# A change to a kernel

A Trainium2 kernel in Tile. Each change is traced through the code before it is run; then its result is given, and at the end why.

## The inputs

From the reference program:

~~~python
D_MODEL = 1024
BATCH = 1
SEQ = 2048
DEPTH = 1
HEAD_DIM = 64
HEADS_PER_GROUP = 8
ATTN_GROUPS = ((128, 1), (512, 4), (2048, 16))
N_GROUPS = len(ATTN_GROUPS)
N_ATTN_HEADS = N_GROUPS * HEADS_PER_GROUP
ATTN_WIDTH = HEADS_PER_GROUP * HEAD_DIM
QKV_WIDTH = N_GROUPS * 3 * ATTN_WIDTH
BLOCK = 128
POOL_WINDOWS = (2, 4, 8, 16)
POOL_GROUPS = len(POOL_WINDOWS)
POOL_WIDTH = D_MODEL // 2
PGW = POOL_WIDTH // POOL_GROUPS
NUM_BUCKETS = 32
MAX_DISTANCE = 2048
EPS = 1e-6
SPLIT_SIZES = (QKV_WIDTH, ATTN_WIDTH, POOL_WIDTH, POOL_WIDTH, D_MODEL, D_MODEL)
SPLIT_POINTS = (QKV_WIDTH,
                QKV_WIDTH + ATTN_WIDTH,
                QKV_WIDTH + ATTN_WIDTH + POOL_WIDTH,
                QKV_WIDTH + ATTN_WIDTH + 2 * POOL_WIDTH,
                QKV_WIDTH + ATTN_WIDTH + 2 * POOL_WIDTH + D_MODEL)
IN_WIDTH = QKV_WIDTH + ATTN_WIDTH + 2 * POOL_WIDTH + 2 * D_MODEL
kernel_name = "hybrid_dilated_attn_pool_gated_block"
def setup_inputs(seed: int = 0) -> dict:
    key = jax.random.key(seed)
    ks = jax.random.split(key, 14)
    f32 = jnp.float32
    nrm = lambda k, shape, s: (jax.random.normal(k, shape, f32) * s).astype(f32)
    return {
        "x": nrm(ks[0], (BATCH, SEQ, D_MODEL), 1.0),
        "c": nrm(ks[1], (BATCH, D_MODEL), 1.0),
        "norm_g": 1.0 + nrm(ks[2], (DEPTH, D_MODEL), 0.05),
        "w_ada": nrm(ks[3], (DEPTH, D_MODEL, 3 * D_MODEL), 0.5 * D_MODEL ** -0.5),
        "b_ada": nrm(ks[4], (DEPTH, 3 * D_MODEL), 0.01),
        "w_in": nrm(ks[5], (DEPTH, D_MODEL, IN_WIDTH), D_MODEL ** -0.5),
        "pool_w": nrm(ks[6], (DEPTH, POOL_GROUPS, PGW, PGW), PGW ** -0.5),
        "pool_scale": 1.0 + nrm(ks[7], (DEPTH, POOL_WIDTH), 0.1),
        "w_attn_br": nrm(ks[8], (DEPTH, ATTN_WIDTH, D_MODEL), ATTN_WIDTH ** -0.5),
        "w_pool_br": nrm(ks[9], (DEPTH, POOL_WIDTH, D_MODEL), POOL_WIDTH ** -0.5),
        "w_out": nrm(ks[10], (DEPTH, D_MODEL, D_MODEL), D_MODEL ** -0.5),
        "rel_bias": nrm(ks[11], (NUM_BUCKETS, N_ATTN_HEADS), 0.5),
        "final_g": 1.0 + nrm(ks[12], (D_MODEL,), 0.05),
    }
def setup_inputs(seed=0):
    import zlib
    import numpy as np
    out = dict(_drawn_inputs(seed))
    spreads = {}
    factors = {'norm_g': 3.259, 'b_ada': 8.0}
    for name, (base, spread) in spreads.items():
        noise = np.random.default_rng([zlib.crc32(name.encode()), seed]).standard_normal(out[name].shape)
        drawn = base * np.exp(spread * noise) if base else spread * noise
        out[name] = __import__('jax').numpy.asarray(drawn.astype(out[name].dtype))
    for name, factor in factors.items():
        out[name] = (out[name] * factor).astype(out[name].dtype)
    return out
~~~

## The kernel

This version passes the check below.

~~~python
from contextlib import ExitStack
from itertools import chain, islice
import numpy as np
import concourse.bass as bass
import concourse.tile as tile
from concourse import mybir
from concourse.masks import make_identity
from concourse._compat import with_exitstack
F32 = mybir.dt.float32
F32R = mybir.dt.float32r
AF = mybir.ActivationFunctionType
ALU = mybir.AluOpType
AX = mybir.AxisListType
PSUM = bass.MemoryType.PSUM
DRAM = bass.MemoryType.DRAM
P = 128
S = 2048
D = 1024
HALF = 1024
KC = D // P
NH = 8
EPS = 1e-6
NEG = -1e30
OFF_Z, OFF_U, OFF_ZP, OFF_GA, OFF_GP = 4608, 5120, 5632, 6144, 7168
WINS = (2, 4, 8, 16)
STEP = (1, 4, 8)
NHIST = (1, 4, 8)
GORDER = (1, 2, 0)
PAD = 16
FW = 383
RW = 132
NBIG = 34
def buckets():
    n = np.arange(S + 1)
    nf = np.maximum(n, 1).astype(np.float32)
    large = 16 + (np.log(nf / np.float32(16)) / np.float32(np.log(S / 16)) * np.float32(16)).astype(np.int32)
    return np.where(n < 16, n, np.minimum(large, 31))
def bucket_table():
    bucket = buckets()
    tab = np.zeros((33, 3, FW), np.float32)
    for g in range(3):
        for s in range(FW):
            e = 255 - s
            if 0 <= e <= (128, 128, 256)[g] and (g < 2 or e % 2 == 0):
                tab[bucket[e * STEP[g]], g, s] = 1.0
            else:
                tab[32, g, s] = NEG
    return tab
def prev_masks():
    k, q = np.arange(P)[:, None], np.arange(P)[None]
    return np.concatenate([k > q, (k + q) % 2 == 1], axis=1).astype(np.float32)
def stream():
    seq = []
    for hp in range(4):
        for g in GORDER:
            b = g * 1536 + hp * P
            seq += [("in", b + 512, "col"), ("in", b, "col"), ("in", b + 1024, "col")]
    seq += [("in", OFF_U + c * P, "col") for c in range(4)]
    seq += [("in", OFF_ZP + c * P, "col") for c in range(4)]
    for off, br in ((OFF_GP, "pbr"), (OFF_GA, "abr")):
        if br == "abr":
            seq += [("in", OFF_Z + c * P, "col") for c in range(4)]
        for u in range(4):
            seq += [("in", off + u * 256, "col"), (br, u * 256, "wide0"), ("in", off + u * 256 + P, "col")]
    seq += [("out", n * 256, k) for n in range(4) for k in ("wide0", "wide1")]
    return seq
def pack_weights(w):
    res = []
    for src, c0, kind in stream():
        a = w[src].reshape(-1, P, w[src].shape[1])
        if kind == "col":
            a = a[:, :, c0:c0 + P]
        else:
            k0 = 4 * int(kind[-1])
            a = a[k0:k0 + 4, :, c0:c0 + 256]
        res.append(a.transpose(1, 0, 2).reshape(P, 1024))
    return np.stack(res)
def tview(ap, g, t):
    if g == 0:
        return ap[:, t * P:(t + 1) * P]
    if g == 1:
        n, r = divmod(t, 4)
        return ap[:, 512 * n + r:512 * (n + 1):4]
    return ap[:, t::8]
def by_tile(ap, g):
    return ap if g == 0 else ap.rearrange("p (i r) -> p r i", r=STEP[g])
def kslot(g, t):
    if g == 1:
        n, r = divmod(t, 4)
        return r * 256 + n * P
    return t * P
def run(*gens):
    for g in gens:
        for _ in g:
            pass
def weave(main, n_main, side, n_side, skip=0):
    done = 0
    for i, _ in enumerate(main):
        while i >= skip and done < (i + 1 - skip) * n_side // (n_main - skip):
            done += 1
            next(side, None)
def mixed(main, side):
    for _ in main:
        next(side, None)
        yield
@with_exitstack
def block_kernel(ctx: ExitStack, tc: tile.TileContext, x, cols, b_gate, w_ada, wpk, pool_w, rel_bias, final_g, onehot,
                 cntw, prevs, out):
    nc = tc.nc
    const = ctx.enter_context(tc.tile_pool(name="const", bufs=1))
    big = ctx.enter_context(tc.tile_pool(name="big", bufs=NBIG))
    wp = ctx.enter_context(tc.tile_pool(name="wp", bufs=1))
    att = ctx.enter_context(tc.tile_pool(name="att", bufs=2))
    sm = ctx.enter_context(tc.tile_pool(name="sm", bufs=4))
    dram = ctx.enter_context(tc.tile_pool(name="dram", bufs=1, space=DRAM))
    ps_mm = ctx.enter_context(tc.tile_pool(name="ps_mm", bufs=2, space=PSUM))
    ps_qk = ctx.enter_context(tc.tile_pool(name="ps_qk", bufs=2, space=PSUM))
    ps_t = ctx.enter_context(tc.tile_pool(name="ps_t", bufs=1, space=PSUM))
    ps_o = ctx.enter_context(tc.tile_pool(name="ps_o", bufs=1, space=PSUM))
    et = mybir.EngineType
    start = ExitStack()
    start.enter_context(tc.manual_schedule(engines={et.PE, et.SP, et.DVE, et.Activation, et.Pool}))
    cnt = [0]
    pending_stores = []
    freed = []
    def store(dst, src, wait=4):
        pending_stores.append([wait, dst, src])
    def tick(n=1):
        for p in pending_stores:
            p[0] -= n
        freed[:] = [i - 1 for i in freed]
        while freed and freed[0] <= 0:
            freed.pop(0)
            fetch_part()
        while pending_stores and pending_stores[0][0] <= 0:
            _, dst, src = pending_stores.pop(0)
            nc.sync.dma_start(out=dst, in_=src)
    def b4(dtype=F32, name="b", n=HALF):
        cnt[0] += 1
        return big.tile([P, n], dtype, name=f"{name}{cnt[0]}", tag="b")
    def mm():
        return ps_mm.tile([P, HALF], F32, name="mm", tag="mm")
    def tp():
        return ps_t.tile([P, 512], F32, name="tp", tag="tp")
    seq = stream()
    n_blocks = len(seq)
    first_out = n_blocks - 8
    order = (list(range(n_blocks)) + list(range(first_out, n_blocks))) * 2
    raws, parts, state = {}, {}, {"raw": 0, "part": 0, "used": 0}
    def fetch_raw():
        i = state["raw"]
        if i < len(order):
            t = wp.tile([P, HALF], F32, name="wraw", tag="wraw", bufs=2)
            nc.sync.dma_start(out=t, in_=wpk[order[i]])
            raws[i] = t
            state["raw"] += 1
    def fetch_part(copy=nc.vector.tensor_copy):
        i = state["part"]
        if i >= 2 * len(order):
            return
        b, q = divmod(i, 2)
        raw = raws[b][:, q * 512:(q + 1) * 512]
        hi = wp.tile([P, 512], F32R, name="whi", tag="whi", bufs=6)
        lo = wp.tile([P, 512], F32R, name="wlo", tag="wlo", bufs=6)
        copy(out=hi, in_=raw)
        nc.gpsimd.tensor_tensor(out=lo, in0=raw, in1=hi.bitcast(F32), op=ALU.subtract)
        parts[i] = (hi, lo)
        state["part"] += 1
        if q == 1:
            del raws[b]
            fetch_raw()
    def take(kind):
        b = state["used"]
        state["used"] += 1
        assert seq[order[b]][2] == kind, (seq[order[b]], kind)
        n = P if kind == "col" else 256
        res = []
        for q in range(2):
            hi, lo = parts.pop(2 * b + q)
            res += [(hi[:, i:i + n], lo[:, i:i + n]) for i in range(0, 512, n)]
        return res
    def free():
        freed.append(2)
    def split(dst_hi, dst_lo, src, eng=nc.gpsimd):
        nc.scalar.copy(out=dst_hi, in_=src)
        eng.tensor_tensor(out=dst_lo, in0=src, in1=dst_hi.bitcast(F32), op=ALU.subtract)
    def mm3(ps, wparts, mparts, csl=slice(0, P), frees=True):
        nk = len(wparts)
        for k in range(nk):
            whi, wlo = wparts[k][0][:, csl], wparts[k][1][:, csl]
            mhi, mlo = mparts[k]
            for j, (w, m) in enumerate(((whi, mhi), (whi, mlo), (wlo, mhi))):
                for n in range(2):
                    nc.tensor.matmul(ps[:, n * 512:(n + 1) * 512], lhsT=w, rhs=m[:, n * 512:(n + 1) * 512],
                                     start=(k == 0 and j == 0), stop=(k == nk - 1 and j == 2))
            if frees and k in (nk // 2 - 1, nk - 1):
                free()
            tick()
            yield
    ident = const.tile([P, P], F32, name="ident")
    make_identity(nc, ident)
    ones = const.tile([P, P], F32, name="ones")
    nc.vector.memset(ones, 1.0)
    col = const.tile([P, 36], F32, name="col")
    nc.sync.dma_start(out=col, in_=cols)
    c_col, ng_col, bsh_col, bsc_col, psc_col = (col[:, a:b] for a, b in ((0, 8), (8, 16), (16, 24), (24, 32), (32, 36)))
    cw = const.tile([P, 4, 16], F32, name="cw")
    prevm = const.tile([P, 2, P], mybir.dt.bfloat16, name="prevm")
    mhalf = const.tile([P, 1], F32, name="mhalf")
    nc.vector.memset(mhalf, -0.5)
    def load_x(h, p, dst):
        nc.sync.dma_start(out=dst, in_=x[h * HALF + p * P:h * HALF + (p + 1) * P, :])
    def rstd(ssq, eng=nc.vector):
        ms = sm.tile([P, 1], F32, name="ms")
        eng.tensor_scalar(out=ms, in0=ssq, scalar1=1.0 / D, scalar2=EPS, op0=ALU.mult, op1=ALU.add)
        r = sm.tile([P, 1], F32, name="r")
        nc.gpsimd.tensor_tensor(out=r, in0=ms, in1=mhalf, op=ALU.pow)
        return r
    def new_x(h, p):
        xt = b4(name="x")
        load_x(h, p, xt)
        return xt
    def x_norm(xt):
        junk = att.tile([P, D], mybir.dt.bfloat16, name="junk", tag="l", bufs=3)
        ssq = sm.tile([P, 1], F32, name="ssq")
        nc.scalar.activation(out=junk, in_=xt, func=AF.Square, accum_out=ssq)
        r = rstd(ssq, nc.gpsimd)
        nc.vector.tensor_scalar(out=xt, in0=xt, scalar1=r, scalar2=None, op0=ALU.mult)
        return xt
    btab = dram.tile([3, NH, P, 256], F32, name="btab")
    fd = dram.tile([3, NH, FW], F32, name="fd")
    rb = const.tile([33, 24], F32, name="rb")
    nc.vector.memset(rb, 1.0)
    nc.sync.dma_start(out=rb[0:32, :], in_=rel_bias)
    oh = b4(name="oh")
    oh2 = b4(name="oh")
    nc.sync.dma_start(out=oh[0:33, :2 * FW], in_=onehot[:, :2 * FW])
    nc.sync.dma_start(out=oh2[0:33, :FW], in_=onehot[:, 2 * FW:])
    def offset_rows():
        for g in range(3):
            src = oh2[0:33, :FW] if g == 2 else oh[0:33, g * FW:(g + 1) * FW]
            ps = bank(g)
            nc.tensor.matmul(ps[0:NH, :FW], lhsT=rb[:, g * NH:(g + 1) * NH], rhs=src, start=True, stop=True)
            f = b4(name="fs")[:NH, :FW]
            nc.scalar.copy(out=f, in_=ps[0:NH, :FW])
            nc.sync.dma_start(out=fd[g], in_=f)
    def bias_tables():
        for g in GORDER:
            src = bass.AP(tensor=fd.tensor, offset=fd.offset + g * NH * FW + 127, ap=[[FW, NH], [-1, P], [1, 256]])
            nc.sync.dma_start(out=btab[g], in_=src)
    wav = w_ada.rearrange("(k p) n -> p k n", p=P)
    def bank(i):
        if i % 4 < 2:
            return ps_qk.tile([P, 512], F32, name="hp", tag="qk")
        return tp() if i % 4 == 2 else ps_o.tile([P, 512], F32, name="ops", tag="ops")
    def transposed_x(tiles, p0, hp_):
        n = len(tiles) * P
        for k in range(KC):
            ps = bank(k)
            for j, xt in enumerate(tiles):
                nc.tensor.transpose(ps[:, j * P:(j + 1) * P], xt[:, k * P:(k + 1) * P], ident)
            if len(hp_) == k:
                hp_.append((b4(F32R, "hhi"), b4(F32R, "hlo")))
            hi, lo = (t[:, p0 * P:p0 * P + n] for t in hp_[k])
            t = att.tile([P, 512], F32, name="hraw", tag="l", bufs=3)[:, :n]
            nc.scalar.activation(out=t, in_=ps[:, :n], func=AF.Identity, scale=gmul[:, k:k + 1],
                                 bias=shift_c[:, k:k + 1])
            nc.vector.tensor_copy(out=hi, in_=t)
            (nc.gpsimd if k % 2 else nc.vector).tensor_tensor(out=lo, in0=t, in1=hi.bitcast(F32), op=ALU.subtract)
            yield
    xT = [b4(name="xT") for _ in range(KC)]
    def raw_x(q, k):
        ps = bank(k)
        for j in range(4):
            nc.tensor.transpose(ps[:, j * P:(j + 1) * P], xs[4 * q + j][:, k * P:(k + 1) * P], ident)
        nc.scalar.copy(out=xT[k][:, q * 512:(q + 1) * 512], in_=ps)
    shift_c = const.tile([P, KC], F32, name="shift_c")
    scale_c = const.tile([P, KC], F32, name="scale_c")
    gmul = const.tile([P, KC], F32, name="gmul")
    hparts = []
    xs = [new_x(0, p) for p in range(8)]
    def ada_load(b):
        ts = []
        for q in range(4):
            t = b4(name="wada")
            for j in range(2):
                nc.sync.dma_start(out=t.rearrange("p (k j n) -> p k j n", j=2, n=256)[:, :, j, :],
                                  in_=wav[:, 2 * q:2 * q + 2, j * D + b * 256:j * D + b * 256 + 256])
            ts.append(t)
        return ts
    def ada_add(acc, t, k):
        if k == 0:
            nc.vector.tensor_scalar(out=acc, in0=t, scalar1=c_col[:, 0:1], scalar2=None, op0=ALU.mult)
        else:
            nc.vector.scalar_tensor_tensor(out=acc, in0=t, scalar=c_col[:, k:k + 1], in1=acc, op0=ALU.mult, op1=ALU.add)
    def ada_sum(ts, acc, ks):
        for k in ks:
            ada_add(acc, ts[k // 2][:, (k % 2) * 512:(k % 2) * 512 + 512], k)
    def ada_columns(b, acc):
        ps = bank(2 + b % 2)
        for i in range(4):
            nc.tensor.matmul(ps[:, i:i + 1], lhsT=acc[:, i * P:(i + 1) * P], rhs=ones[:, 0:1], start=(i == 0),
                             stop=(i == 3))
        bs = slice(2 * b, 2 * b + 2)
        nc.vector.tensor_tensor(out=scale_c[:, bs], in0=ps[:, 2:4], in1=bsc_col[:, bs], op=ALU.add)
        nc.vector.scalar_tensor_tensor(out=gmul[:, bs], in0=scale_c[:, bs], scalar=1.0, in1=ng_col[:, bs], op0=ALU.add,
                                       op1=ALU.mult)
        nc.vector.tensor_tensor(out=shift_c[:, bs], in0=ps[:, 0:2], in1=bsh_col[:, bs], op=ALU.add)
    def h_chunk(k, eng):
        t = xT[k]
        nc.scalar.activation(out=t, in_=t, func=AF.Identity, scale=gmul[:, k:k + 1], bias=shift_c[:, k:k + 1])
        hi, lo = b4(F32R, "hhi"), b4(F32R, "hlo")
        nc.scalar.copy(out=hi, in_=t)
        eng.tensor_tensor(out=lo, in0=t, in1=hi.bitcast(F32), op=ALU.subtract)
        hparts.append((hi, lo))
    def tile_constants():
        pm = b4(name="pm", n=2 * P)
        nc.sync.dma_start(out=pm, in_=prevs)
        nc.gpsimd.tensor_copy(out=prevm.rearrange("k m q -> k (m q)"), in_=pm)
    def next_h(hp_, tiles):
        for p in range(0, 8, 2):
            for i, _ in enumerate(transposed_x(tiles[p:p + 2], p, hp_)):
                if p and p < 6 and i in (3, 4):
                    x_norm(tiles[p + i - 1])
                yield
            if p < 4:
                tiles += [new_x(1, p + 4), new_x(1, p + 5)]
    kh = [[dram.tile([NHIST[g], P, 2, P], F32, name=f"kh{g}_{q}") for q in range(4)] for g in range(3)]
    vh = [[dram.tile([NHIST[g], P, P], F32, name=f"vh{g}_{q}") for q in range(4)] for g in range(3)]
    attn_d = [dram.tile([P, 4, HALF], F32, name=f"attn_d{h}") for h in range(2)]
    rows = [[dram.tile([HALF, 2, RW], F32, name=f"rows{h}_{q}") for q in range(4)] for h in range(2)]
    ucar = const.tile([P, 4, PAD], F32, name="ucar")
    gate_d = dram.tile([P, D], F32, name="gate_d")
    def first_unit(res):
        g = GORDER[0]
        blocks = [ada_load(0)]
        fetch_raw()
        fetch_raw()
        for b in range(1, 4):
            blocks.append(ada_load(b))
        accs = [b4(name="ada")[:, :512] for _ in range(4)]
        for p in range(6):
            x_norm(xs[p])
        for k in range(2):
            raw_x(0, k)
        x_norm(xs[6])
        ada_sum(blocks[0], accs[0], range(2))
        for k in range(2, 4):
            raw_x(0, k)
        x_norm(xs[7])
        for k in range(4, 8):
            raw_x(0, k)
        offset_rows()
        ada_sum(blocks[0], accs[0], range(2, 8))
        for k in range(8):
            raw_x(1, k)
        ada_columns(0, accs[0])
        for _ in range(6):
            fetch_part()
        ada_sum(blocks[1], accs[1], range(2))
        wts = [take("col") for _ in range(3)]
        kp, qp = mm(), mm()
        vp = [ps_qk.tile([P, 512], F32, name="vp", tag="qk") for _ in range(2)]
        dsts = [[kp[:, :512], kp[:, 512:]], [qp[:, :512], qp[:, 512:]], vp]
        def products(k, bs):
            hhi, hlo = hparts[k]
            for b in bs:
                whi, wlo = wts[b][k]
                for j, (w, m) in enumerate(((whi, hhi), (whi, hlo), (wlo, hhi))):
                    for n in range(2):
                        nc.tensor.matmul(dsts[b][n], lhsT=w, rhs=m[:, n * 512:(n + 1) * 512],
                                         start=(k == 0 and j == 0), stop=(k == KC - 1 and j == 2))
        for b in range(4):
            h_chunk(2 * b, nc.gpsimd if 0 < b < 3 else nc.vector)
            if b < 3:
                ada_sum(blocks[b + 1], accs[b + 1], range(4 if b else 2, 8))
            if b < 2:
                ada_sum(blocks[b + 2], accs[b + 2], range(4))
            h_chunk(2 * b + 1, nc.gpsimd if b < 3 else nc.vector)
            if 0 < b < 3:
                ada_columns(b + 1, accs[b + 1])
            products(2 * b, range(2))
            if b == 0:
                ada_columns(b + 1, accs[b + 1])
            products(2 * b, range(2, 3))
            tick()
            products(2 * b + 1, range(3))
            if b % 2:
                for _ in range(3):
                    free()
            tick()
        tick()
        bias_tables()
        nc.sync.dma_start(out=cw, in_=cntw)
        put_k(0, g, 0, kp, res)
        put_q(g, qp, res)
        vT = res["vT"] = b4(name="vT")
        for n in range(2):
            nc.scalar.copy(out=vT.rearrange("p (r n i) -> p n r i", r=4, n=2)[:, n],
                           in_=vp[n].rearrange("p (i r) -> p r i", r=4))
        load_bias(g, 0, res)
    def by_slot(t, g):
        return t if g == 0 else t.rearrange("p (r i) -> p r i", r=STEP[g])
    def put_k(h, g, hp, ps, res):
        nh = NHIST[g]
        khi, klo = b4(F32R, "khi"), b4(F32R, "klo")
        nc.scalar.copy(out=by_slot(khi, g), in_=by_tile(ps, g))
        nc.vector.tensor_tensor(out=by_slot(klo, g), in0=by_tile(ps, g), in1=by_slot(khi, g).bitcast(F32),
                                op=ALU.subtract)
        if h == 0:
            for i, t in enumerate((khi, klo)):
                if g == 1:
                    src = t.rearrange("p (r n i) -> p r n i", r=4, n=2)[:, :, 1, :]
                else:
                    src = t[:, HALF - nh * P:].rearrange("p (t i) -> p t i", i=P)
                store(kh[g][hp][:, :, i, :].rearrange("t p i -> p t i"), src.bitcast(F32))
        res["k"] = khi, klo
    def put_q(g, ps, res):
        qhi, qlo = b4(F32R, "qhi"), b4(F32R, "qlo")
        nc.scalar.activation(out=by_slot(qhi, g), in_=by_tile(ps, g), func=AF.Copy, scale=0.125)
        nc.vector.scalar_tensor_tensor(out=by_slot(qlo, g), in0=by_tile(ps, g), scalar=0.125,
                                       in1=by_slot(qhi, g).bitcast(F32), op0=ALU.mult, op1=ALU.subtract)
        res["q"] = qhi, qlo
    def load_bias(g, hp, res):
        bt = res["bias"] = att.tile([P, 2, 256], F32, name="bias", tag="bias", bufs=2)
        nc.sync.dma_start(out=bt, in_=btab[g, 2 * hp:2 * hp + 2].rearrange("h q k -> q h k"))
    def unit(h, g, hp, hparts, res):
        ps = mm()
        yield from mm3(ps, take("col"), hparts)
        put_k(h, g, hp, ps, res)
        ps = mm()
        yield from mm3(ps, take("col"), hparts)
        put_q(g, ps, res)
        load_bias(g, hp, res)
        ps = mm()
        yield from mm3(ps, take("col"), hparts)
        vT = res["vT"] = b4(name="vT")
        nc.scalar.copy(out=by_slot(vT, g), in_=by_tile(ps, g))
    def attention(h, g, hp, res):
        ks, qs = res["k"], res["q"]
        v = b4(name="v")
        vcur = [v[:, t * P:(t + 1) * P] for t in range(8)]
        bt = res["bias"]
        edge = lambda t: g == 2 or (g == 1 and t < 4) or (g == 0 and t == 0)
        st = [{} for _ in range(8)]
        if g == 0:
            attnT = b4(name="attnT")
        def prefetch(t):
            if t >= 8:
                return
            d = st[t]
            d["prev"] = None
            if h == 1 and edge(t):
                ht = {0: 0, 1: t % 4, 2: t}[g]
                d["kh"] = att.tile([P, 2, 256], F32R, name="khist", tag="khist", bufs=3)
                nc.sync.dma_start(out=d["kh"][:, :, 0:P].bitcast(F32), in_=kh[g][hp][ht])
                k0 = kslot(g, t)
                for i in range(2):
                    nc.sync.dma_start(out=d["kh"][:, i, P:256].bitcast(F32), in_=ks[i][:, k0:k0 + P].bitcast(F32))
                d["prev"] = att.tile([P, P], F32, name="vhist", tag="vhist", bufs=4)
                nc.sync.dma_start(out=d["prev"], in_=vh[g][hp][ht])
            elif not edge(t):
                d["prev"] = vcur[t - (1, 4)[g]]
        def flip(q):
            ps = tp()
            for t in range(4 * q, 4 * q + 4):
                k0 = kslot(g, t)
                nc.tensor.transpose(ps[:, (t % 4) * P:(t % 4) * P + P], res["vT"][:, k0:k0 + P], ident)
            nc.scalar.copy(out=v[:, q * 512:(q + 1) * 512], in_=ps)
            for t in range(4 * q, 4 * q + 4) if h == 0 else ():
                i = t - 8 + NHIST[g]
                if i >= 0 and g < 2:
                    store(vh[g][hp][i], vcur[t])
                elif i >= 0:
                    for j in range(2):
                        store(vh[g][hp][i][1 - j::2], vcur[t][j::2])
        def logits(t):
            d = st[t]
            if g == 0:
                d["row3"] = sm.tile([P, 3, RW], F32, name="row3", tag="row3", bufs=5)
                nc.sync.dma_start(out=d["row3"][:, 0:2, :], in_=rows[h][hp][t * P:(t + 1) * P])
                d["rw"] = d["row3"][:, 2, :]
            else:
                d["rw"] = sm.tile([P, RW], F32, name="row", tag="row", bufs=5)
            nk = d["nk"] = P if h == 0 and edge(t) else 256
            l = d["l"] = att.tile([P, 2, 256], F32, name="l", tag="l", bufs=3)
            rw = d["rw"]
            k0 = kslot(g, t)
            if nk == P:
                keys = [k[:, k0:k0 + P] for k in ks]
            elif not edge(t):
                keys = [k[:, k0 - P:k0 + P] for k in ks]
            else:
                keys = [d["kh"][:, i, :] for i in range(2)]
            qt = [q[:, k0:k0 + P] for q in qs]
            qks = [ps_qk.tile([P, 512], F32, name="qk", tag="qk") for _ in range(2)]
            for j, (qi, ki) in enumerate(((0, 0), (1, 0), (0, 1))):
                for i in range(2):
                    a = slice(64 * i, 64 * i + 64)
                    nc.tensor.matmul(qks[i][:, :nk], lhsT=qt[qi][a], rhs=keys[ki][a], start=(j == 0), stop=(j == 2))
            nm = rw[:, 128:130]
            for i in range(2):
                nc.vector.tensor_tensor_reduce(out=l[:, i, :nk], in0=qks[i][:, :nk], in1=bt[:, i, 256 - nk:],
                                               scale=-1.0, scalar=1e38, op0=ALU.add, op1=ALU.min,
                                               accum_out=nm[:, i:i + 1])
            for i in range(2):
                nc.scalar.activation(out=l[:, i, :nk], in_=l[:, i, :nk], func=AF.Exp, scale=-1.0,
                                     bias=nm[:, i:i + 1], accum_out=rw[:, 130 + i:131 + i])
            if nk == 256:
                prev, cur = l[:, :, 0:P], l[:, :, P:256]
                if g < 2:
                    d["far"] = sm.tile([P, 2], F32, name="far")
                    junk = att.tile([P, P], mybir.dt.bfloat16, name="dot", tag="dot", bufs=1)
                    nc.vector.tensor_tensor(out=cur, in0=cur, in1=prev, op=ALU.add)
                    for i in range(2):
                        nc.vector.tensor_tensor_reduce(out=junk, in0=prev[:, i, :], in1=ident, scale=1.0, scalar=0.0,
                                                       op0=ALU.mult, op1=ALU.add, accum_out=d["far"][:, i:i + 1])
                else:
                    for i in range(2):
                        nc.vector.tensor_tensor(out=cur[:, :, i::2], in0=cur[:, :, i::2], in1=prev[:, :, 1 - i::2],
                                                op=ALU.add)
        def transposed(t):
            d = st[t]
            nk = d["nk"]
            pps = tp()[:, :256].rearrange("p (i q) -> p i q", i=2)
            for i in range(2):
                nc.tensor.transpose(pps[:, i, :], d["l"][:, i, nk - P:nk], ident)
            pT = d["pT"] = att.tile([P, 2, 2, P], F32, name="pT", tag="pT", bufs=2)
            nc.scalar.copy(out=pT[:, 1], in_=pps)
            if nk == 256:
                m = prevm[:, g // 2, :].unsqueeze(1).broadcast_to([P, 2, P])
                nc.gpsimd.tensor_tensor(out=pT[:, 0], in0=pT[:, 1], in1=m, op=ALU.mult)
                nc.gpsimd.tensor_tensor(out=pT[:, 1], in0=pT[:, 1], in1=pT[:, 0], op=ALU.subtract)
                if g < 2:
                    vd = d["vd"] = att.tile([P, P], F32, name="vd", tag="vd", bufs=2)
                    nc.gpsimd.tensor_tensor(out=vd, in0=d["prev"], in1=vcur[t], op=ALU.subtract)
        def output(t):
            d = st[t]
            ops = ps_o.tile([P, 512], F32, name="ops", tag="ops")
            full = d["nk"] == 256
            vs = [(1, vcur[t])] + ([(0, d["prev"])] if full else [])
            for i in range(2):
                hs = slice(i * 64, (i + 1) * 64)
                for b, vv in vs:
                    nc.tensor.matmul(ops[:, hs], lhsT=d["pT"][:, b, i, :], rhs=vv[:, hs], start=(b == 1),
                                     stop=(b == 0 or not full))
            rw = d["rw"]
            if full and g < 2:
                for i in range(2):
                    hs = slice(i * 64, (i + 1) * 64)
                    nc.vector.scalar_tensor_tensor(out=rw[:, hs], in0=d["vd"][:, hs], scalar=d["far"][:, i:i + 1],
                                                   in1=ops[:, hs], op0=ALU.mult, op1=ALU.add)
            else:
                nc.vector.tensor_copy(out=rw[:, 0:P], in_=ops[:, :P])
            if g:
                dst = rows[h][hp][:, g - 1, :]
                if g == 1:
                    n, r = divmod(t, 4)
                    dst = dst[512 * n + r:512 * (n + 1):4, :]
                else:
                    dst = dst[t::8, :]
                store(dst, rw, 2)
                return
            row = d["row3"]
            nm, den = row[:, :, 128:130], row[:, :, 130:132]
            mn = sm.tile([P, 1, 2], F32, name="mn")
            nc.vector.tensor_reduce(out=mn.rearrange("p o h -> p (o h)"), in_=nm.rearrange("p g h -> p h g"),
                                    axis=AX.X, op=ALU.min)
            e = sm.tile([P, 3, 2], F32, name="e")
            nc.vector.tensor_tensor(out=e, in0=mn.broadcast_to([P, 3, 2]), in1=nm, op=ALU.subtract)
            nc.scalar.activation(out=e, in_=e, func=AF.Exp)
            wd = sm.tile([P, 3, 2], F32, name="wd")
            nc.vector.tensor_tensor(out=wd, in0=e, in1=den, op=ALU.mult)
            sd = sm.tile([P, 1, 2], F32, name="sd")
            nc.vector.tensor_reduce(out=sd.rearrange("p o h -> p (o h)"), in_=wd.rearrange("p g h -> p h g"),
                                    axis=AX.X, op=ALU.add)
            nc.vector.reciprocal(out=sd, in_=sd)
            nc.vector.tensor_tensor(out=e, in0=e, in1=sd.broadcast_to([P, 3, 2]), op=ALU.mult)
            ov = row[:, :, 0:P].rearrange("p g (h c) -> p g h c", c=64)
            nc.vector.tensor_tensor(out=ov, in0=ov, in1=e.unsqueeze(3).broadcast_to([P, 3, 2, 64]), op=ALU.mult)
            nc.vector.tensor_tensor(out=row[:, 0, 0:P], in0=row[:, 0, 0:P], in1=row[:, 1, 0:P], op=ALU.add)
            nc.vector.tensor_tensor(out=row[:, 0, 0:P], in0=row[:, 0, 0:P], in1=row[:, 2, 0:P], op=ALU.add)
        def joined(t):
            aps = tp() if t < 7 else ps_o.tile([P, 512], F32, name="ops", tag="ops")
            nc.tensor.transpose(aps[:, :P], st[t]["row3"][:, 0, 0:P], ident)
            nc.scalar.copy(out=attnT[:, t * P:(t + 1) * P], in_=aps[:, :P])
        prefetch(0)
        prefetch(1)
        yield
        for s in range(12):
            if s < 8:
                prefetch(s + 2)
                logits(s)
                yield
            if s < 2:
                flip(s)
                yield
            if 1 <= s < 9:
                transposed(s - 1)
                yield
            if 2 <= s < 10:
                output(s - 2)
                yield
            if g == 0 and 4 <= s:
                joined(s - 4)
                yield
        if g == 0:
            store(attn_d[h][:, hp, :], attnT)
    def sigmoid(ps):
        s = b4(name="sg")
        nc.scalar.activation(out=s, in_=ps, func=AF.Sigmoid)
        return s
    def msplit(m, eng=nc.gpsimd):
        hi, lo = b4(F32R, "mhi"), b4(F32R, "mlo")
        nc.scalar.copy(out=hi, in_=m)
        eng.tensor_tensor(out=lo, in0=m, in1=hi.bitcast(F32), op=ALU.subtract)
        return [(hi[:, j * 512:(j + 1) * 512], lo[:, j * 512:(j + 1) * 512]) for j in range(2)]
    def branch(hparts, gated, merged, mparts=None):
        add = bool(merged)
        if not add:
            merged += [[], []]
        for u in range(4):
            if not add:
                for q in range(2):
                    merged[q].append(b4(name="mg"))
            for j in range(2):
                ps = mm()
                yield from mm3(ps, take("col"), hparts)
                sg = sigmoid(ps)
                if j == 0:
                    wb = take("wide0")
                elif u == 3 and add:
                    for i in range(3):
                        mparts += msplit(merged[0][i])
                ps = mm()
                yield from mm3(ps, wb, gated, slice(j * P, (j + 1) * P), frees=(j == 1))
                msl = slice(j * 512, j * 512 + 512)
                for q in range(2):
                    psl = slice(q * 512, q * 512 + 512)
                    if not add:
                        nc.vector.tensor_tensor(out=merged[q][u][:, msl], in0=ps[:, psl], in1=sg[:, psl], op=ALU.mult)
                    else:
                        nc.vector.tensor_tensor(out=sg[:, psl], in0=ps[:, psl], in1=sg[:, psl], op=ALU.mult)
                        m = merged[q][u][:, msl]
                        (nc.vector if u == 3 else nc.gpsimd).tensor_tensor(out=m, in0=m, in1=sg[:, psl], op=ALU.add)
        if add:
            mparts += msplit(merged[0][3])
    def pool_in(h, hparts, pooled, todo):
        for gi in range(4):
            ps = mm()
            for _ in mm3(ps, take("col"), hparts):
                next(todo[0], None) if todo else None
                yield
            cur = b4(name="u0")
            nc.scalar.copy(out=cur, in_=ps)
            todo[:] = [chain(*todo, pool_sums(h, gi, cur, pooled))]
    def pool_sums(h, gi, u0, pooled):
        pad = ucar[:, gi, :]
        if h == 0:
            pad = sm.tile([P, PAD], F32, name="pad", tag="pad")
            nc.vector.memset(pad, 0.0)
            nc.vector.tensor_copy(out=ucar[:, gi, :], in_=u0[:, HALF - PAD:])
        cur = u0
        d = 1
        while d < WINS[gi]:
            nxt = b4(name="us")
            nc.vector.tensor_tensor(out=nxt[:, d:], in0=cur[:, d:], in1=cur[:, :HALF - d], op=ALU.add)
            nc.vector.tensor_tensor(out=nxt[:, :d], in0=cur[:, :d], in1=pad[:, PAD - d:], op=ALU.add)
            if 2 * d < WINS[gi]:
                npad = sm.tile([P, PAD], F32, name="pad", tag="pad")
                nc.vector.tensor_tensor(out=npad[:, 2 * d - 1:], in0=pad[:, 2 * d - 1:], in1=pad[:, d - 1:PAD - d],
                                        op=ALU.add)
                pad = npad
            cur = nxt
            d *= 2
            yield
        if h == 0:
            nc.vector.tensor_tensor(out=cur[:, :PAD], in0=cur[:, :PAD], in1=cw[:, gi, :], op=ALU.mult)
        nc.vector.scalar_tensor_tensor(out=cur, in0=cur, scalar=1.0 / WINS[gi], in1=u0, op0=ALU.mult, op1=ALU.subtract)
        yield
        phi, plo = b4(F32R, "phi"), b4(F32R, "plo")
        split(phi, plo, cur)
        pooled.append((phi, plo))
        yield
    def pool_weights():
        pw = b4(name="pw", n=512)
        nc.sync.dma_start(out=pw.rearrange("c (g e) -> c g e", e=P), in_=pool_w.rearrange("g c e -> c g e"))
        pwh = b4(F32R, "pwh", 512)
        pwl = b4(F32R, "pwl", 512)
        split(pwh, pwl, pw)
        return pwh, pwl
    def pool_out(hparts, pooled, gated, pwh, pwl, todo):
        for gi in range(4):
            ps = mm()
            for _ in mm3(ps, take("col"), hparts):
                next(todo[0], None)
                yield
            assert len(pooled) > gi
            sg = sigmoid(ps)
            nc.vector.tensor_tensor(out=sg, in0=ps, in1=sg, op=ALU.mult)
            phi, plo = pooled[gi]
            gsl = slice(gi * P, (gi + 1) * P)
            for q in range(2):
                sl = slice(q * 512, (q + 1) * 512)
                ps = bank(q)
                for i, (w, m) in enumerate(((pwh, phi), (pwh, plo), (pwl, phi))):
                    nc.tensor.matmul(ps, lhsT=w[:, gsl], rhs=m[:, sl], start=(i == 0), stop=(i == 2))
                nc.vector.scalar_tensor_tensor(out=sg[:, sl], in0=ps, scalar=psc_col[:, gi:gi + 1], in1=sg[:, sl],
                                               op0=ALU.mult, op1=ALU.mult)
            ghi, glo = b4(F32R, "gphi"), b4(F32R, "gplo")
            split(ghi, glo, sg)
            gated.append((ghi, glo))
    def attn_gate(h, hparts, gated):
        for c in range(4):
            ps = mm()
            yield from mm3(ps, take("col"), hparts)
            sg = sigmoid(ps)
            nc.vector.tensor_tensor(out=sg, in0=ps, in1=sg, op=ALU.mult)
            at = b4(name="at")
            nc.sync.dma_start(out=at, in_=attn_d[h][:, c, :])
            nc.gpsimd.tensor_tensor(out=at, in0=at, in1=sg, op=ALU.mult)
            ghi, glo = b4(F32R, "gahi"), b4(F32R, "galo")
            split(ghi, glo, at)
            gated.append((ghi, glo))
    def gate_rows():
        bg = b4(name="bg")
        nc.sync.dma_start(out=bg, in_=b_gate.partition_broadcast(P))
        acc = b4(name="ada")
        ts = []
        for k in range(KC + 2):
            if k < KC:
                ts.append(b4(name="wada"))
                nc.sync.dma_start(out=ts[k], in_=wav[:, k, 2 * D:])
            if k >= 2:
                ada_add(acc, ts[k - 2], k - 2)
            yield
        for _ in range(4):
            yield
        for n in range(2):
            sl = slice(n * 512, (n + 1) * 512)
            ps = tp()
            nc.tensor.matmul(ps, lhsT=ones, rhs=acc[:, sl], start=True, stop=True)
            nc.vector.tensor_tensor(out=bg[:, sl], in0=ps, in1=bg[:, sl], op=ALU.add)
            yield
        nc.sync.dma_start(out=gate_d, in_=bg)
    def out_half(h, q, mparts, rows_bc):
        gate_bc, fg_bc = rows_bc
        lag = 2 - h * q
        ys, ssqs = [], []
        for p in range(4):
            y = b4(name="y")
            load_x(h, 4 * q + p, y)
            ys.append(y)
            ssqs.append(sm.tile([P, 4], F32, name="ssq4"))
        def finish(n, p, t):
            y = ys[p][:, n * 256:(n + 1) * 256]
            (nc.gpsimd if n < 2 else nc.vector).tensor_tensor(out=y, in0=y, in1=t, op=ALU.add)
            nc.scalar.activation(out=t, in_=y, func=AF.Square, accum_out=ssqs[p][:, n:n + 1])
        def normed(p):
            y = ys[p]
            ssq = sm.tile([P, 1], F32, name="ssq")
            nc.vector.tensor_reduce(out=ssq, in_=ssqs[p], axis=AX.X, op=ALU.add)
            r = rstd(ssq, nc.gpsimd)
            yo = b4(name="yo")
            nc.vector.tensor_tensor(out=yo, in0=y, in1=fg_bc, op=ALU.mult)
            nc.scalar.activation(out=yo, in_=yo, func=AF.Copy, scale=r)
            t0 = h * HALF + (4 * q + p) * P
            store(out[t0:t0 + P, :], yo, 2)
        for n in range(4):
            wo = take("wide0") + take("wide1")
            pst = mm()
            def product(k, p, fresh, last, pos):
                mhi, mlo = (t[:, p * P:(p + 1) * P] for t in mparts[k])
                for i, (st, mv) in enumerate(((mhi, wo[k][0]), (mhi, wo[k][1]), (mlo, wo[k][0]))):
                    nc.tensor.matmul(pst[:, pos:pos + 256], lhsT=st, rhs=mv, start=(fresh and i == 0),
                                     stop=(last and i == 2))
            if n < 3:
                for k in range(KC):
                    for p in range(4):
                        product(k, p, k == 0 and p % 2 == 0, k == KC - 1 and p % 2 == 1, p * 256)
                    if k % 2:
                        free()
                    tick()
                    yield
                t = b4(name="yt").rearrange("p (t c) -> p t c", c=256)
                gn = gate_bc[:, n * 256:(n + 1) * 256].unsqueeze(1).broadcast_to([P, 4, 256])
                nc.vector.tensor_tensor(out=t, in0=pst.rearrange("p (t c) -> p t c", c=256), in1=gn, op=ALU.mult)
                for p in range(4):
                    finish(n, p, t[:, p, :])
            else:
                for p in range(4):
                    if p:
                        pst = mm()
                    for k in range(KC):
                        product(k, p, k == 0, k == KC - 1, 0)
                        if p == 3 and k % 2:
                            free()
                        if k % 4 == 3:
                            tick()
                            yield
                    t = att.tile([P, 256], F32, name="yt", tag="pT", bufs=2)
                    nc.vector.tensor_tensor(out=t, in0=pst[:, :256], in1=gate_bc[:, n * 256:],
                                            op=ALU.mult)
                    finish(n, p, t)
                    if p >= lag:
                        normed(p - lag)
                for p in range(4 - lag, 4):
                    normed(p)
    for h in range(2):
        queue, n_queue = iter(()), 0
        gates = gate_rows() if h == 0 else iter(())
        for hp in range(4):
            for g in GORDER:
                res = {}
                if not (h or hp) and g == GORDER[0]:
                    first_unit(res)
                    start.close()
                    ctx.enter_context(tc.manual_schedule(engines={et.PE, et.SP}))
                    tile_constants()
                else:
                    main = unit(h, g, hp, hparts, res)
                    weave(mixed(main, gates) if hp or g == GORDER[-1] else main, 24, queue, n_queue, 1)
                    run(queue)
                queue = attention(h, g, hp, res)
                n_queue = 28 if g else 36
        pooled, merged, gated = [], [], []
        pwh, pwl = pool_weights()
        todo = []
        weave(pool_in(h, hparts, pooled, todo), 32, queue, n_queue)
        run(queue)
        run(pool_out(hparts, pooled, gated, pwh, pwl, todo))
        run(branch(hparts, gated, merged))
        gated = []
        run(attn_gate(h, hparts, gated))
        m0 = []
        run(branch(hparts, gated, merged, m0))
        rows_bc = b4(name="gate"), b4(name="fg")
        nc.sync.dma_start(out=rows_bc[0], in_=gate_d)
        nc.sync.dma_start(out=rows_bc[1], in_=final_g.partition_broadcast(P))
        mparts = []
        xs1, hparts = [], [] if h == 0 else hparts
        def ahead():
            for i in range(4):
                if h == 0:
                    xs1.append(new_x(1, i))
                yield
            for i in range(4):
                mparts.extend(msplit(merged[1][i], nc.vector))
                yield
                if h == 0:
                    x_norm(xs1[i])
                yield
        side = ahead()
        weave(out_half(h, 0, m0, rows_bc), 32, side, 12, 2)
        run(side)
        if h == 0:
            side = next_h(hparts, xs1)
            weave(out_half(h, 1, mparts, rows_bc), 32, side, 32, 1)
            run(side)
        else:
            run(out_half(h, 1, mparts, rows_bc))
    tick(100)
_OUT_SHAPE = (S, D)
def kernel(**inputs):
    import concourse.bacc as _bacc
    import concourse.tile as _tile
    from concourse import mybir as _mybir
    from concourse.bass_utils import run_bass_kernel_spmd as _run
    v = {k: np.asarray(a) for k, a in inputs.items()}
    chunks = lambda a: a.reshape(-1, P).T
    b_ada = v["b_ada"][0]
    cols = np.concatenate([chunks(v["c"][0]), chunks(v["norm_g"][0]), chunks(b_ada[:D]), chunks(b_ada[D:2 * D]),
                           chunks(v["pool_scale"][0])], axis=1)
    cntw = np.stack([np.float32(w) / np.minimum(np.arange(1, PAD + 1), w).astype(np.float32) for w in WINS])
    wpk = pack_weights({"in": v["w_in"][0], "abr": v["w_attn_br"][0], "pbr": v["w_pool_br"][0], "out": v["w_out"][0]})
    arrs = {
        "x": v["x"][0], "cols": cols, "b_gate": b_ada[2 * D:], "w_ada": v["w_ada"][0], "wpk": wpk,
        "pool_w": v["pool_w"][0], "rel_bias": v["rel_bias"], "final_g": v["final_g"],
        "onehot": bucket_table().reshape(33, 3 * FW),
        "cntw": np.ascontiguousarray(np.broadcast_to(cntw, (P, 4, PAD))),
        "prevs": prev_masks(),
    }
    nc = _bacc.Bacc("TRN2", target_bir_lowering=False, num_devices=1)
    arrays, args = {}, []
    for name, a in arrs.items():
        a = np.ascontiguousarray(a)
        arrays[f"in_{name}_dram"] = a
        args.append(nc.dram_tensor(f"in_{name}_dram", a.shape, _mybir.dt.from_np(a.dtype), kind="ExternalInput").ap())
    args.append(nc.dram_tensor("out_0_dram", _OUT_SHAPE, F32, kind="ExternalOutput").ap())
    with _tile.TileContext(nc) as tc:
        block_kernel(tc, *args)
    r = _run(nc, [arrays], core_ids=[0])
    return r.results[0]["out_0_dram"].reshape(1, S, D)
~~~

## The check

Each version is built for the chip and then run in the instruction-level simulator with its race detector on. The run must end, and the outputs must be finite and agree with the reference within bounds. A version can fail by a data race, a semaphore race, a deadlock, NaN or inf, wrong values, a read of memory that it has not written, or a refusal by the build. The simulator fills memory that was never written with NaN and refuses most reads of bytes that still belong to an earlier tile. Tile gives a tile its slot at its first write; tiles of one tag take their slots in the order in which the code first writes them, while other ready work may be reordered; a deadlock over slots is found when the kernel is built. The race detector takes semaphore waits and drains, with what follows from them, as order. Queue order serves between TensorE's matmuls and transposes, except in the row-tile case below; on another engine it does not order a compute instruction's write after an earlier compute instruction's read, whatever the distance. It also counts as data races, when nothing orders them, two engines on one PSUM bank and 32-partition quadrant, reads included; two matmuls from different row tiles of one tiling mode into one bank and quadrant; and two Pool instructions in which different Q7 cores both read or both write the same 16 partitions, the cores being counted from each operand's start partition. A wait on an engine's compute instruction covers its earlier compute instructions. Most reads of SBUF or PSUM bytes last written under another tensor's name are refused, padding included.

## Change 1, to the kernel above

~~~diff
--- before.py
+++ after.py
@@ -150,12 +150,13 @@
     def fetch_raw():
         i = state["raw"]
         if i < len(order):
-            t = wp.tile([P, HALF], F32, name="wraw", tag="wraw", bufs=2)
+            t = b4(name="wraw") if i == 2 else wp.tile([P, HALF], F32, name="wraw", tag="wraw", bufs=2)
             nc.sync.dma_start(out=t, in_=wpk[order[i]])
             raws[i] = t
             state["raw"] += 1
-    def fetch_part(copy=nc.vector.tensor_copy):
-        i = state["part"]
+    def fetch_part(i=None, copy=nc.vector.tensor_copy):
+        if i is None:
+            i = state["part"]
         if i >= 2 * len(order):
             return
         b, q = divmod(i, 2)
@@ -165,7 +166,7 @@
         copy(out=hi, in_=raw)
         nc.gpsimd.tensor_tensor(out=lo, in0=raw, in1=hi.bitcast(F32), op=ALU.subtract)
         parts[i] = (hi, lo)
-        state["part"] += 1
+        state["part"] = max(state["part"], i + 1)
         if q == 1:
             del raws[b]
             fetch_raw()
@@ -174,11 +175,10 @@
         state["used"] += 1
         assert seq[order[b]][2] == kind, (seq[order[b]], kind)
         n = P if kind == "col" else 256
-        res = []
-        for q in range(2):
-            hi, lo = parts.pop(2 * b + q)
-            res += [(hi[:, i:i + n], lo[:, i:i + n]) for i in range(0, 512, n)]
-        return res
+        return halves(2 * b, n) + halves(2 * b + 1, n)
+    def halves(i, n):
+        hi, lo = parts.pop(i)
+        return [(hi[:, j:j + n], lo[:, j:j + n]) for j in range(0, 512, n)]
     def free():
         freed.append(2)
     def split(dst_hi, dst_lo, src, eng=nc.gpsimd):
@@ -241,11 +241,11 @@
             src = oh2[0:33, :FW] if g == 2 else oh[0:33, g * FW:(g + 1) * FW]
             ps = bank(g)
             nc.tensor.matmul(ps[0:NH, :FW], lhsT=rb[:, g * NH:(g + 1) * NH], rhs=src, start=True, stop=True)
-            f = b4(name="fs")[:NH, :FW]
+            f = att.tile([P, 512], F32, name="fs", tag="l", bufs=3)[:NH, :FW]
             nc.scalar.copy(out=f, in_=ps[0:NH, :FW])
             nc.sync.dma_start(out=fd[g], in_=f)
-    def bias_tables():
-        for g in GORDER:
+    def bias_tables(gs):
+        for g in gs:
             src = bass.AP(tensor=fd.tensor, offset=fd.offset + g * NH * FW + 127, ap=[[FW, NH], [-1, P], [1, 256]])
             nc.sync.dma_start(out=btab[g], in_=src)
     wav = w_ada.rearrange("(k p) n -> p k n", p=P)
@@ -301,6 +301,8 @@
         for i in range(4):
             nc.tensor.matmul(ps[:, i:i + 1], lhsT=acc[:, i * P:(i + 1) * P], rhs=ones[:, 0:1], start=(i == 0),
                              stop=(i == 3))
+        return ps
+    def ada_scale(b, ps):
         bs = slice(2 * b, 2 * b + 2)
         nc.vector.tensor_tensor(out=scale_c[:, bs], in0=ps[:, 2:4], in1=bsc_col[:, bs], op=ALU.add)
         nc.vector.scalar_tensor_tensor(out=gmul[:, bs], in0=scale_c[:, bs], scalar=1.0, in1=ng_col[:, bs], op0=ALU.add,
@@ -333,12 +335,12 @@
     gate_d = dram.tile([P, D], F32, name="gate_d")
     def first_unit(res):
         g = GORDER[0]
+        accs = [t[:, i * 512:(i + 1) * 512] for t in (b4(name="ada"), b4(name="ada")) for i in range(2)]
         blocks = [ada_load(0)]
-        fetch_raw()
-        fetch_raw()
+        for _ in range(3):
+            fetch_raw()
         for b in range(1, 4):
             blocks.append(ada_load(b))
-        accs = [b4(name="ada")[:, :512] for _ in range(4)]
         for p in range(6):
             x_norm(xs[p])
         for k in range(2):
@@ -354,35 +356,38 @@
         ada_sum(blocks[0], accs[0], range(2, 8))
         for k in range(8):
             raw_x(1, k)
-        ada_columns(0, accs[0])
-        for _ in range(6):
-            fetch_part()
-        ada_sum(blocks[1], accs[1], range(2))
-        wts = [take("col") for _ in range(3)]
+        ps = ada_columns(0, accs[0])
+        for i in (0, 2, 4):
+            fetch_part(i)
+        ada_scale(0, ps)
+        bias_tables(GORDER[:1])
+        load_bias(g, 0, res)
+        wts = [halves(i, P) for i in (0, 2, 4)]
+        state["used"] += 3
         kp, qp = mm(), mm()
         vp = [ps_qk.tile([P, 512], F32, name="vp", tag="qk") for _ in range(2)]
         dsts = [[kp[:, :512], kp[:, 512:]], [qp[:, :512], qp[:, 512:]], vp]
-        def products(k, bs):
+        def products(k, js):
             hhi, hlo = hparts[k]
-            for b in bs:
-                whi, wlo = wts[b][k]
-                for j, (w, m) in enumerate(((whi, hhi), (whi, hlo), (wlo, hhi))):
+            for j in js:
+                for b in range(3):
+                    w, m = (wts[b][k][j == 1], hlo if j == 2 else hhi)
                     for n in range(2):
                         nc.tensor.matmul(dsts[b][n], lhsT=w, rhs=m[:, n * 512:(n + 1) * 512],
                                          start=(k == 0 and j == 0), stop=(k == KC - 1 and j == 2))
         for b in range(4):
-            h_chunk(2 * b, nc.gpsimd if 0 < b < 3 else nc.vector)
+            h_chunk(2 * b, nc.vector if b == 0 else nc.gpsimd)
+            if b == 0:
+                for i in (1, 3, 5):
+                    fetch_part(i, nc.scalar.copy)
+                for w, q in zip(wts, (1, 3, 5)):
+                    w += halves(q, P)
+            h_chunk(2 * b + 1, nc.gpsimd if b < 3 else nc.vector)
             if b < 3:
-                ada_sum(blocks[b + 1], accs[b + 1], range(4 if b else 2, 8))
-            if b < 2:
-                ada_sum(blocks[b + 2], accs[b + 2], range(4))
-            h_chunk(2 * b + 1, nc.gpsimd if b < 3 else nc.vector)
-            if 0 < b < 3:
-                ada_columns(b + 1, accs[b + 1])
-            products(2 * b, range(2))
-            if b == 0:
-                ada_columns(b + 1, accs[b + 1])
-            products(2 * b, range(2, 3))
+                ada_sum(blocks[b + 1], accs[b + 1], range(8))
+            products(2 * b, range(3))
+            if b < 3:
+                ada_scale(b + 1, ada_columns(b + 1, accs[b + 1]))
             tick()
             products(2 * b + 1, range(3))
             if b % 2:
@@ -390,7 +395,7 @@
                     free()
             tick()
         tick()
-        bias_tables()
+        bias_tables(GORDER[1:])
         nc.sync.dma_start(out=cw, in_=cntw)
         put_k(0, g, 0, kp, res)
         put_q(g, qp, res)
@@ -398,7 +403,6 @@
         for n in range(2):
             nc.scalar.copy(out=vT.rearrange("p (r n i) -> p n r i", r=4, n=2)[:, n],
                            in_=vp[n].rearrange("p (i r) -> p r i", r=4))
-        load_bias(g, 0, res)
     def by_slot(t, g):
         return t if g == 0 else t.rearrange("p (r i) -> p r i", r=STEP[g])
     def put_k(h, g, hp, ps, res):
~~~

### Trace

1. Hunks, in order.
 - `fetch_raw`: raw 2 comes from pool `big` (tag "b"); every other raw stays in "wraw", bufs=2.
 - `fetch_part`: takes an index `i` and a copy engine; `state["part"]` becomes a maximum.
 - `take`/`halves`: splits the pop of `parts`.
 - `offset_rows`: `f` moves from tag "b" to att tag "l" (bufs=3).
 - `bias_tables(gs)`: takes a list of groups.
 - `ada_columns`/`ada_scale`: matmuls separated from the DVE part.
 - `first_unit`: two shared acc tiles, three initial raws, parts fetched 0,2,4 then 1,3,5, products reordered, `load_bias` moved ahead of the loop.

2. Products: does each term appear once? `w, m = (wts[b][k][j == 1], hlo if j == 2 else hhi)` gives (whi,hhi), (wlo,hhi), (whi,hlo). `start` is at k=0, j=0 and `stop` at k=7, j=2, per destination half. `w += halves(q, P)` extends the list in place, so k=4..7 exist before `products(4, ...)`. The sums are the same three terms.

3. `f` in tag "l": [128,512] F32 is 2 KiB, the size of the other "l" tiles. ACT writes rows 0..7, columns 0..382, and the DMA reads just those. `load_bias` reads `btab[1]` after `bias_tables(GORDER[:1])`, itself after the `fd` writes, all tracked by Tile. Closed.

4. Do the tag "b" slots (34) suffice at the start? `ada_sum(blocks[0], accs[0], range(2))` releases one wada, so xT6 is the 34th live tile; xs[0..3] are last read by the transposes ahead of the copy into xT7, so xT7 has a slot too. On DVE the next work, `ada_sum(blocks[0], accs[0], range(2, 8))`, needs neither xT7 nor `offset_rows`, and it releases three more wada tiles. The slots suffice there.

5. whi/wlo slots: six slots are filled by parts 0,2,4,1,3,5. The three `free()` calls after `products(3)` fire at the first tick of b=2, when parts 0,2,4 have had their last product. Parts 6,7,8 take those slots. `state["part"]` is 5 after part 4 and 6 after part 5, so the sequence goes on at 6.

6. wraw count. Before: two raws at the start, and each odd part dropped raw b and fetched raw b+2 into the slot just released. Now three are fetched at the start (0,1 in wraw, 2 in big), and each odd part still fetches one. Part 1 fetches raw 3 (slot of raw 0), part 3 fetches raw 4 (slot of raw 1), and part 5 drops raw 2, a big tile, and fetches raw 5. Raw 5 is not index 2, so it asks for wraw while raws 3 and 4 hold both slots. From there each odd part of block b fetches raw b+3, which needs raw b+1 to be fully read. The SP queue is in code order inside each `manual_schedule` region (`manual_schedule(engines={et.PE, et.SP})` later on), so every later SP DMA of the same region stands behind it.

7. Does that stall end in `first_unit`? Raw 5 waits for parts 6 and 7, which need raw 3 (already ahead on SP) and the slots of parts 0 and 2, free after `products(3)`. No SP transfer between feeds that work. Raw 6 waits for parts 8 and 9; raw 7 for 10 and 11; parts 9 to 11 come at the closing tick after b=3. Raw 8 waits for parts 12 and 13, which need block 3's products in the second unit. `bias_tables(GORDER[1:])`, cw and prevs wait behind raw 8, but no PE work of that block needs them; the moved `load_bias` is ahead. That stall ends too.

8. General window. With block X starting, its k=0 tick fires part 2X+5, and that fetches raw X+5. Check: X=3 gives part 11 and raw 8 if its tick were there; part 11 came from the closing ticks, so in the first unit it is earlier, while later units fire it at k=0 (free at k=7 counts 2: 1 at that tick, 0 at the next). Raw X+5 needs raw X+3 read by parts 2X+6 and 2X+7, whose whi slots come from parts 2X and 2X+1. So it needs block X's products through k=7. For eight main yields, any SP DMA issued later cannot start.

9. Middle trips, h=0. In g=1/g=2 attention the row of output(0) (side step 9, i=8) is stored at i=11 behind the stuck raw. logits(5) needs that "row" slot only on DVE, and PE stalls no earlier than logits(6) at i=16, after block products 8..15. For g=0, row3(7) loads at i=16 and `joined(7)` comes at i=23 after that block's matmuls. These escape, narrowly. `ahead` and `next_h` load x well ahead of use.

10. h=1: is a load needed on PE inside the window? `prefetch(t)` for an edge tile writes `d["kh"]` with `nc.sync.dma_start`, and `logits(t)` uses it as `keys` in PE matmuls. For g=1, tiles 0..3 are edges. That attention is woven into the second unit of h=1 with `weave(..., 24, queue, 28, 1)`. At i=0 the tick issues the raw DMA of step 8. At i=1, 1*28//23 = 1: `prefetch(0)` and `prefetch(1)` issue khist and vhist DMAs behind it. At i=2, 56//23 = 2: `logits(0)` puts its matmuls on PE.

11. Parity at that unit: every block frees twice, `out_half` four times per two blocks, so the odd part fires at the k=0 tick throughout. `order` still has many raws left, so the fetch is real.

12. The cycle: logits(0) on PE waits for khist; khist waits on SP behind the raw X+5 DMA; that waits for a wraw slot, released after part 2X+7; part 2X+7 needs its whi and wlo slots, held by part 2X+1 until block X's k=4..7 matmuls, which follow logits(0) in PE's fixed order. PE and SP are both in manual order, so no reordering opens it.

13. Weighing: arithmetic, shapes and early buffers hold. The extra raw of lookahead in two slots closes a wait cycle on fixed queues, independent of timing, and slot deadlocks surface when the kernel is built, before any values are compared. The forecast is a deadlock.

Verdict before the run: it deadlocks (chance of passing: 5 in 100).

### Result

The version deadlocked.

~~~text
DeadlockException: Deadlock detected!
Tile pad_6662 (needed by I-6663, InstTensorTensor from kernel.py::675) is waiting for a slot of tag 'pad' (without tag= or offset=, a tile's tag is its name) of pool 'sm' (bufs=4); all of that tag's slots are held by pad_6246, pad_6451, pad_6457, pad_6656.
Tile wraw_1190 (needed by I-1191, InstDMACopy from kernel.py::154) is waiting for a slot of tag 'wraw' (without tag= or offset=, a tile's tag is its name) of pool 'wp' (bufs=2); all of that tag's slots are held by wraw_1033, wraw_872.
Tile whi_1349 (needed by I-1351, InstTensorCopy from kernel.py::166) is waiting for a slot of tag 'whi' (without tag= or offset=, a tile's tag is its name) of pool 'wp' (bufs=6); all of that tag's slots are held by whi_1029, whi_1123, whi_1186, whi_1252, whi_868, whi_951.
Tile tp_1282 (needed by I-1283, InstMatmult from kernel.py::472) is waiting for a slot of tag 'tp' (without tag= or offset=, a tile's tag is its name) of pool 'ps_t' (bufs=1); all of that tag's slots are held by tp_1240.
If the tiles on a line above must be live at the same time, raise bufs= for their tag or give some of them another tag.
  line 894, in kernel: with _tile.TileContext(nc) as tc:
~~~

## Trying a fix

`wraw_1190` waits for `wraw_872` or `wraw_1033`; `whi_1349` must read `wraw_872` first, but six whi tiles hold its slots. Numbers suggest the third unit, likely: raw 11 behind raws 9 and 10, part 19 behind part 13. Part 13 is released by block 6's last products. Before them on PE stands `tp_1282`, line 472, likely `flip(1)`, behind `flip(0)`'s `tp_1240`. Its copy first writes `v`, tag "b", after `bg`, whose SP load `gate_rows` issues behind raw 11. This is step 12's cycle, closed earlier through `bg`; step 9 missed it. The pad line looks downstream. The extra initial raw set it off: part 5 frees a big slot yet requests wraw. The lookahead must fall back to two. Skipping that fetch needs no third wraw buffer.

~~~diff
--- before.py
+++ after.py
@@ -170,5 +170,6 @@
         if q == 1:
             del raws[b]
-            fetch_raw()
+            if b != 2:
+                fetch_raw()
     def take(kind):
         b = state["used"]
~~~

Parts 1 and 3 fetch raws 3 and 4, part 5 fetches none, and part 7 fetches raw 5 into the slot of raw 3 that it has just read. From there block b again fetches raw b+2, as in the passing kernel, so `bg` and khist no longer stand behind an unread raw. No memory is added and no raw index is skipped. A race or slot fault hidden in the reordered first unit remains the risk, but its order looks sound. Chance of passing: 87 in 100.

The patched version passed the check.

The run confirms that dropping the fetch after part 5 removes this deadlock, and that the values and races hold in the check; the patched version was not run on a chip. It does not single out the `bg` link: the unit was read from id spacing, and no run moved that load alone. The patch cures the fault. It gives up the third raw of lookahead after block 2; the first unit's three early raws stay.

## Why change 1 failed

The rules that decide it are printed under The check and in the code: tiles of one tag are first written in code order, and `manual_schedule` keeps PE and SP in code order. Before the change each odd part of block b asked for raw b+2, whose slot that same part had just finished reading, so no load on SP stood behind a raw that needed later PE products. The patch restores that, and it is a cure.

On a chip. The build stops while the instructions are being ordered, so no program exists and nothing reaches a chip.

The trace in hindsight. The forecast was right. Steps 6 and 8 decided it: one raw too many and its chain of wraw, whi and PE, which a load behind the raw on SP then closes.

Step 7 is false where it says that prevs waits behind raw 8 and that no PE work needs it. prevs fills `pm`, a tag "b" tile first written before `v`, so with prevs behind raw 8 the flips of the second unit would have stopped PE in the same way. By the spacing of its ids the message shows the build past that unit, so prevs did not stand behind raw 8, likely because it is issued under the second `manual_schedule`.

Step 9 is false: "These escape, narrowly". It leaves out `gate_rows` and its `bg` load. Its g=0 case is likely wrong too, though it was not reached: `row3` of tile 0 is first written by the load at i=2, behind the raw of i=0. The next tile's `row3` comes behind it in the tag's order, and its `nm` lies in that tile, so the exponentials that `transposed(1)` reads on PE at i=6 wait for it.

Step 10's khist link lies in h=1, so it was not the first stall; whether it would also close was not run. The patched version passes with the same attention and gate code and lookahead b+2.

To carry over. When a prefetch gets a one-off extra buffer, check whether releasing that buffer also triggers the steady-state refill, and which slot that refill then waits for. If the wait needs later work of a code-ordered engine, follow every load behind it on a code-ordered queue, including how its tile holds back later tiles of the same tag.
